# A change to a kernel

A Trainium2 kernel in raw Bass. Each change is traced through the code before it is run; then its result is given, and at the end why.

## The inputs

From the reference program:

~~~python
D_MODEL = 1024
BATCH = 1
SEQ = 256
DEPTH = 1
DEC_BATCH = 8
DEC_SEQ = 4
PAST_LEN = 2048
PAGE_SIZE = 128
D_MIX = D_MODEL
SSD_WIDTH = D_MIX // 2
SSD_HEAD_DIM = 64
SSD_HEADS = SSD_WIDTH // SSD_HEAD_DIM
SSD_GROUPS = 2
HEADS_PER_GROUP = SSD_HEADS // SSD_GROUPS
D_STATE = 128
CONV_W = 4
CONV_DIM = SSD_WIDTH + 2 * SSD_GROUPS * D_STATE
SSD_CHUNK = 128
MLP_WIDTH = D_MIX - SSD_WIDTH
MLP_HEADS = 8
MLP_HEAD_DIM = MLP_WIDTH // MLP_HEADS
MLP_CHUNK = 128
IN_DIM = SSD_WIDTH + CONV_DIM + SSD_HEADS + 2 * MLP_WIDTH
N_EXPERTS = 32
TOP_K = 4
D_FF = D_MODEL
SWIGLU_LIMIT = 7.0
SWIGLU_ALPHA = 1.702
MOE_BLOCK = 128
PLE_DIM = 256
EPS = 1e-6
kernel_name = "hymba_ssd_chunkmlp_moe_step"
~~~

The reference program's inputs, by name, type and shape:

~~~text
x_prompt: float32 [1, 256, 1024]
x_sample: float32 [8, 4, 1024]
state_ssm: float32 [1, 8, 8, 64, 128]
state_conv: float32 [1, 8, 3, 1024]
p_prompt: float32 [1, 1, 256, 256]
p_sample: float32 [1, 8, 4, 256]
norm_mix_g: float32 [1, 1024]
w_in: float32 [1, 1024, 2568]
conv_w: float32 [1, 4, 1024]
conv_b: float32 [1, 1024]
dt_bias: float32 [1, 8]
a_log: float32 [1, 8]
d_skip: float32 [1, 8]
ssd_norm_g: float32 [1, 512]
v_norm_g: float32 [1, 512]
v_norm_b: float32 [1, 512]
w_spatial: float32 [1, 8, 128, 128]
b_spatial: float32 [1, 8, 128]
mlp_out_g: float32 [1, 512]
w_out: float32 [1, 1024, 1024]
norm_moe_g: float32 [1, 1024]
w_router: float32 [1, 1024, 32]
b_router: float32 [1, 32]
w_up: float32 [1, 32, 1024, 2048]
b_up: float32 [1, 32, 2048]
w_down: float32 [1, 32, 1024, 1024]
b_down: float32 [1, 32, 1024]
norm_ple_g: float32 [1, 1024]
w_ple_gate: float32 [1, 1024, 1024]
w_ple_proj: float32 [1, 256, 1024]
norm_final_g: float32 [1024]
~~~

## The kernel

This version passes the check below. Parts that the changes do not touch are left out, as marked.

~~~python
from contextlib import ExitStack
import concourse.bass as bass
from concourse import mybir
ALU = mybir.AluOpType
ACT = mybir.ActivationFunctionType
AX_X = mybir.AxisListType.X
F32 = mybir.dt.float32
BF16 = mybir.dt.bfloat16
I32 = mybir.dt.int32
P = 128
D = 1024
KD = D // P
T_PROMPT, B_S, L_S = 256, 8, 4
T_S = B_S * L_S
T = T_PROMPT + T_S
ROWS = [128, 128, T_S]
TOK = [slice(0, 128), slice(128, 256), slice(256, T)]
NCH = 3
ORDER = (2, 0, 1)
SSD, HEADS, HD, GROUPS, HPG, N_ST = 512, 8, 64, 2, 4, 128
CONV = 1024
MLP, MHEADS, MHD = 512, 8, 64
NE, TOPK, FF = 32, 4, 1024
PLE = 256
CAP = 64
PASSES = -(-T // CAP)
NCOL = PASSES * NE + 2
# ... lines 28 to 30 left out
def plan_psum():
    both = [(c, hf) for c in range(NCH) for hf in range(2)]
    jobs = [("gx", 1, None)]
# ... lines 34 to 43 left out
    jobs += [(("h0T", b), 1, (2, 3, 4, 5)) for b in range(B_S)]
    jobs += [(("st", c), 1, (7, 0)) for c in range(2)]
    jobs += [(("yd", 0), 1, 2), (("yd", 1), 1, 3), ("yo1", 1, 4), (("yd", 2), 1, 5)]
    jobs += [("zuv2", 8, 7)] + [(("ns", 0, t), 4, (2, 3, 4, 5)) for t in range(4)] + [(("v", 0), 1, 6)]
    jobs += [(("ns", 1, t), 4, (0, 1, 2, 3)) for t in range(4)] + [(("v", 1), 1, 7), ("hf", 1, 4)]
    jobs += [(("u", 0), 1, 5), (("u", 1), 1, 6)]
    few = (7, 6, 5)
    jobs += [(("cat", c, 0), 1, (2, 3, 4)) for c in ORDER] + [(("sp", n), 1, few) for n in (2, "a", "b")]
    jobs += [(("wo", 2), 4, 0)] + [(("wo", c, hf), 1, 1 + 2 * c + hf) for c in range(2) for hf in range(2)]
    jobs += [(("cat", c, 1), 1, few) for c in ORDER]
    jobs += [(("mT", 2, 0), 1, 5), (("mT", 2, 1), 1, 6), (("lgT", 2), 1, 7), (("lg", 2), 1, 0)]
    jobs += [(("mT", 0, 0), 1, 1), (("mT", 0, 1), 1, 2), (("lgT", 0), 1, 7), (("lg", 0), 1, 0), (("mT", 1, 0), 1, 5)]
# ... lines 56 to 62 stand in the diff
            place[name] = (list(full), list(free))
            continue
        if not isinstance(bank, int):
# ... lines 66 to 72 left out
def build(nc, I, O):
    PS = plan_psum()
    ctx = ExitStack()
    with ctx:
        def sb(name, shape, dt=F32):
            return ctx.enter_context(nc.sbuf_tensor(name, shape, dt))
        def semaphores(text):
            return {n: ctx.enter_context(nc.semaphore(n)) for n in text.split()}
# ... lines 81 to 84 left out
        ident, upper, strict, ones, negm = (sb(n, [P, P]) for n in ("ident", "upper", "strict", "ones", "negm"))
# ... lines 86 to 105 left out
        npi = sb("npi", [1, 2], I32)
# ... lines 107 to 127 left out
        rdiag, rsb, pbrow = view(6912, NCH, P), view(7296, T), view(7584, 3 * HEADS)[0:1]
# ... lines 129 to 167 left out
        gsel = view(7168, NCH, P)
        aT_flat = aT[:, :, :].rearrange("p k t -> p (k t)")
        xT = aT_flat[:, 0:1024].rearrange("p (x k s) -> p x k s", x=2, k=KD)
        ysb = aT_flat[:, 1024:2048]
        sel = aT_flat[:, 2048:2240].bitcast(BF16).rearrange("p (x c s) -> p x c s", x=2, c=NCH)
        pos_t, gate_t = view(15872, NCH, NCOL), view(16358, NCH, NCOL)
# ... lines 174 to 176 left out
        gselT = view(17620, T)
# ... lines 178 to 196 left out
        w_pg = ring[:, 0:8192].rearrange("p (k n) -> p k n", k=KD)
        N_TILES, UP_TILES, N_BUFS, BODY, MID = 6, 4, 8, 4, 4
        def buf(x, j):
            return (N_TILES * x + j) % N_BUFS
        def nth(q, x, j):
            return (BODY * N_TILES // N_BUFS) * q + (N_TILES * x + j) // N_BUFS + 1
        def tile_of(x, j, n=1):
            r = buf(x, j)
            return ring[:, 4096 * r:4096 * (r + n)] if r < N_TILES else view(7680 + 4096 * (r - N_TILES), 4096 * n)
        def up_cols(x, j, a, hf, n):
            row = tile_of(x, j)[:, 2048 * a:2048 * a + 2048]
            return row.rearrange("p (q h m w) -> p q h m w", h=2, m=2, w=4)[:, :, hf, n, :]
        bank = [ctx.enter_context(nc.psum_tensor(f"bank{b}", [P, 512], F32)) for b in range(8)]
        bup_split = nc.dram_tensor("bup_split", [3, NE, 2 * FF + D], BF16, kind="Internal").ap()
        bank_full = [ctx.enter_context(nc.semaphore(f"bank_full{b}")) for b in range(8)]
        bank_free = [ctx.enter_context(nc.semaphore(f"bank_free{b}")) for b in range(8)]
# ... lines 213 to 219 stand in the diff
            "gm_in pre_ok root_ok xact_ok xdtd_ok xt_full xt_ready y_full y_ok y_out ygs yn_ok yo_ok ysb_ok z_in")
        xbc_in = [ctx.enter_context(nc.semaphore(f"xbc_in{q}")) for q in range(5)]
        x_in = [ctx.enter_context(nc.semaphore(f"x_in{c}")) for c in range(NCH)]
        pw_in = [ctx.enter_context(nc.semaphore(f"pw_in{q}")) for q in range(2)]
        w_full = [ctx.enter_context(nc.semaphore(f"w_full{s}")) for s in range(N_BUFS)]
        s_full = [ctx.enter_context(nc.semaphore(f"s_full{s}")) for s in range(2)]
        s_free = [ctx.enter_context(nc.semaphore(f"s_free{s}")) for s in range(2)]
        SCATTER = [(2, None), (0, 0), (0, 1), (1, 0), (1, 1)]
        S_JOBS = [3, 2]
        S_READS = [4, 2]
        S_BASE = 8
# ... lines 231 to 234 left out
        def stored(eng, name):
            b, _, _, after = PS[name]
            eng.wait_ge(bank_free[b], after)
        def scatter_reads(j):
            return sum(2 if SCATTER[m][0] == 2 else 1 for m in range(j % 2, j + 1, 2))
        def freed(name):
            return bank_free[PS[name][0]]
        PP, PP_BANK = [(2, None), (0, 0), (0, 1), (1, 0), (1, 1)], [3, 5, 6, 7, 0]
# ... lines 243 to 248 stand in the diff
        N_CONST = 9
        CV_ROWS = T_S + (L_S + 3) * B_S
        CH = [(c, hf) for c in range(NCH) for hf in range(2)]
        hs3 = lambda ap: ap.rearrange("p (h d) -> p h d", d=HD)
        def over(ap, shape):
            return ap.unsqueeze(2).to_broadcast(shape)
        block = ctx.enter_context(nc.Block())
        @block.sync
        def _(sp):
# ... lines 258 to 260 left out
            sp.dma_start(h[0:T_S, 2, :], I["x_sample"].rearrange("b s d -> (b s) d")).then_inc(x_in[2], 16)
            w_in = I["w_in"][0].rearrange("(k p) n -> p k n", p=P)
            o = SSD + CONV
            for q, ks in enumerate(XBC_PIECES):
                sp.dma_start(w_xbc[:, ks, :], w_in[:, ks, SSD:o]).then_inc(xbc_in[q], 16)
                if q == 2:
                    with nc.allow_non_contiguous_dma(reason="eight dt columns"):
                        sp.dma_start(w_dt, w_in[:, :, o:o + HEADS]).then_inc(S["dt_in"], 16)
            sp.dma_start(wsp, I["w_spatial"][0].rearrange("h i j -> i h j")).then_inc(S["wsp_in"], 16)
            sp.dma_start(bsn[0:MHEADS, :], I["b_spatial"][0]).then_inc(S["bs_in"], 16)
            sp.dma_start(brow[:, :], I["b_router"][0].partition_broadcast(P)).then_inc(S["brow_in"], 16)
# ... lines 272 to 274 left out
            sp.dma_start(bup_f[:, 512:768], I["b_down"][0].rearrange("e (q n) -> (e q) n", n=256)).then_inc(S["bup_in"], 16)
            sp.dma_start(w_zuv[1], w_in[:, :, o + HEADS:o + HEADS + MLP]).then_inc(S["u_in"], 16)
            sp.dma_start(w_zuv[2], w_in[:, :, o + HEADS + MLP:o + HEADS + 2 * MLP]).then_inc(S["v_in"], 16)
            sp.dma_start(vgb[:, 0, :], I["v_norm_g"][0].partition_broadcast(P)).then_inc(S["vgb_in"], 16)
            sp.dma_start(vgb[:, 1, :], I["v_norm_b"][0].partition_broadcast(P)).then_inc(S["vgb_in"], 16)
            sp.dma_start(wrt[:, :, :], I["w_router"][0].rearrange("(k p) n -> p k n", p=P)).then_inc(S["wrt_in"], 16)
# ... lines 281 to 283 left out
            sp.dma_start(h0, I["state_ssm"][0].rearrange("b h q n -> b (h q) n").rearrange("b (t p) n -> p b t n", p=P))\
              .then_inc(S["h0_in"], 16)
            b, full, _, _ = PS[("xbc", 7)]
            sp.wait_ge(bank_full[b], full)
            sp.dma_start(w_o, I["w_out"][0].rearrange("(k p) n -> p k n", p=P)).then_inc(S["wo_in"], 16)
# ... lines 289 to 295 left out
            def down_rows(ap, j):
                rows = ap.rearrange("(p b) n -> p b n", b=8)
                return rows[:, 4 * j:4 * j + 4, :].rearrange("p b n -> p (b n)")
# ... lines 299 to 332 left out
            def fetch(i, e, x, js=range(N_TILES)):
                for j in js:
                    before, k = (i - 2, j + 4) if j < 2 else (i - 1, j - 2)
                    if k < 3:
                        sp.wait_ge(S["w_used"], 4 * before + k + 2)
                    elif k == 3:
                        sp.wait_ge(S["up_full"], 2 * before + 2)
                    elif k == 4:
                        sp.wait_ge(S["w_used"], 4 * before + 5)
                    else:
                        sp.wait_ge(S["y_full"], before + 2)
                    fetch_tile(e, x, j)
            def fetch_wide(i, e, x, js=(0, 2, 4)):
                for j in js:
                    if j == 0:
                        sp.wait_ge(S["y_full"], i)
                        fetch_pair(e, x, 0)
                    elif j == 2:
                        sp.wait_ge(S["w_used"], 4 * (i - 1) + 3)
                        fetch_pair(e, x, 2)
                    else:
                        sp.wait_ge(S["up_full"], 2 * (i - 1) + 2)
                        fetch_pair(e, x, 4)
            last = NE // BODY - 1
            second = up_rows(I["w_up"][0][1], 2, False).rearrange("p (a n) -> p a n", a=2)
            for a in range(2):
                sp.wait_ge(S["w_used"], a + 1)
                sp.dma_start(tile_of(1, 2)[:, 2048 * a:2048 * a + 2048], second[:, a, :]).then_inc(w_full[buf(1, 2)], 16)
# ... lines 361 to 364 left out
            with sp.Fori(1, last) as q:
                for x in range(BODY):
                    fetch_wide(BODY * q + x, BODY * q + x, x)
            sp.wait_ge(S["npass_ok"], 2)
            n_pass = sp.value_load(npi[0:1, 0:1], min_val=1, max_val=PASSES)
            n_more = sp.value_load(npi[0:1, 1:2], min_val=0, max_val=PASSES - 1)
            with sp.If(n_pass > 1):
                with sp.Fori(0, n_more) as r:
                    for x in range(BODY):
                        fetch_wide(r * NE + BODY * last + x, BODY * last + x, x)
                    with sp.Fori(0, last) as q:
# ... lines 376 to 382 stand in the diff
                sp.dma_start(w_pg[:, 4 * q:4 * q + 4, :], wpg[:, 4 * q:4 * q + 4, :]).then_inc(pw_in[q], 16)
            sp.wait_ge(S["h_ok"], 6)
            sp.dma_start(gfin, I["norm_final_g"].partition_broadcast(P)).then_inc(S["gf_in"], 16)
            ypr = O["y_prompt"].rearrange("a (c p) d -> p (a c) d", p=P)
            for n, c in enumerate(ORDER):
                for hf in ((1,) if c == 1 else (0, 1)):
                    half = slice(512 * hf, 512 * hf + 512)
                    sp.wait_ge(S["yo_ok"], 5 if c == 1 else 2 * n + hf + 1)
                    if c < 2:
                        sp.dma_start(ypr[:, c, half], yout[:, c, half]).then_inc(S["y_out"], 16)
# ... lines 393 to 397 left out
        def _(pool):
# ... lines 399 to 404 left out
            pool.affine_select(out=ident[:, :], in_=ident[:, :], compare_op=ALU.not_equal, fill=1.0,
                               base=0, pattern=[[-1, P]], channel_multiplier=1).then_inc(S["ident_ok"], 1)
# ... lines 407 to 499 left out
            def row_rstd(n):
# ... lines 501 to 507 left out
                for k in range(3):
                    step(pool.tensor_scalar(t, out, v, out, ALU.mult, ALU.mult))
                    last = pool.tensor_scalar(out, t, 1.5, out, ALU.add, ALU.mult)
# ... lines 511 to 525 left out
        def _(pe):
            def open_bank(name):
                b, _, before, _ = PS[name]
# ... lines 529 to 550 left out
            def rows_product(tag, c, w, ks=range(KD), first=True, last=True, src=aT, halves=(0, 1), split=False):
                for hf in ((None,) if c == 2 else halves):
                    name = (tag, 2) if c == 2 else (tag, c, hf)
                    o = open_bank(name) if first else bank[PS[name][0]]
                    sums = 2 if split and c == 2 else 1
                    for k in ks:
                        start, stop = first and k - ks[0] < sums, last and ks[-1] - k < sums
                        for f in ((0, 1) if c == 2 else (hf,)):
                            at = T_S * (2 * (k % sums) + f)
                            out = o[at:at + T_S, :] if c == 2 else o[:, :]
                            mm = pe.matmul(out, src[:, k, TOK[c]], w[:, k, 512 * f:512 * f + 512], start=start, stop=stop)
                    if last:
                        close_bank(name, mm)
                return mm
# ... lines 565 to 589 left out
            pe.wait_ge(S["rdiag_ok"], NCH)
            o = open_bank("rsb")
            for c in range(NCH):
                mm = pe.matmul(o[:, TOK[c]], ones[0:ROWS[c], :], rdiag[0:ROWS[c], c, 0:ROWS[c]], start=True, stop=True)
            close_bank("rsb", mm)
            pe.wait_ge(S["dt_in"], 16)
            o = cleared("dtT")
            for k in range(KD):
# ... lines 598 to 608 stand in the diff
            pe.wait_ge(S["sel8_ok"], 1)
            stored(pe, "dtT")
            o = open_bank("dt")
            for c in range(NCH):
                mm = pe.matmul(o[0:ROWS[c], 8 * c:8 * c + 8], dtT[:, TOK[c]], sel8, start=True, stop=True)
# ... lines 614 to 802 left out
            def out_product(c, hf=None, ks=range(4, 8)):
                if ks[0] == 4 and hf != 1:
                    stored(pe, ("cat", c, 1))
                rows_product("wo", c, w_o, ks, first=False, last=ks[-1] == 7, split=True,
                             halves=(0, 1) if hf is None else (hf,))
# ... lines 808 to 904 left out
            def gather(x):
                for d in range(KD):
                    cols = slice(4 * P * (d // 4) + d % 4, 4 * P * (d // 4 + 1), 4)
                    out = bank[2][:, CAP * d:CAP * d + CAP]
                    pe.matmul(out, mbs[0:96, cols], sel[0:96, x, 2, :], start=True, stop=False)
                    for c in range(2):
                        for t in range(3):
                            mm = pe.matmul(out, mbf[:, c, t, cols], sel[:, x, c, :], start=False,
                                           stop=(c == 1 and t == 2))
                mm.then_inc(S["xt_full"], 1)
            pe.sem_inc(S["y_full"], 1)
            for sem in s_full:
                pe.sem_inc(sem, S_BASE)
# ... lines 918 to 935 stand in the diff
                for j in range(UP_TILES):
                    if first and j == 2:
                        pe.wait_ge(S["xt_ready"], 2)
                    pe.wait_ge(w_full[buf(x, j)], landed(q, x, j))
                    row_first = first and j == 0
                    for n, a in ((0, 0), (1, 0), (0, 1), (1, 1)) if row_first else ((0, 0), (0, 1), (1, 0), (1, 1)):
                        for hf in range(2):
                            mm = pe.matmul(bank[n][CAP * hf:CAP * hf + CAP, :], xT[:, odd, 2 * j + a, :],
# ... lines 944 to 946 left out
                        if j == 3 and a == 1:
                            mm.then_inc(S["up_full"], 1)
                    if j < 3:
                        mm.then_inc(S["w_used"], 1)
                    if add_before and j < 3:
# ... lines 952 to 977 stand in the diff
                              b_down3[:, 512 * hf:512 * hf + 512], start=True, stop=False)
                pe.wait_ge(S["a0_free"], i + 2)
                for k in range(8):
# ... lines 981 to 988 stand in the diff
                                       start=False, stop=(k == 7))
                    if k == 7:
# ... lines 991 to 993 left out
            for x in range(BODY):
                expert(0, x, x == 2, x == 0)
            with pe.Fori(1, MID) as q:
                for x in range(BODY):
                    expert(q, x, x % 2 == 0)
            pe.wait_ge(S["pr_in"], 48)
            pe.wait_ge(S["up_free"], 2 * BODY * MID + 1)
# ... lines 1001 to 1004 left out
            pe.wait_ge(S["a0_free"], BODY * MID + 1)
            pe.wait_ge(S["a1_free"], 3 * PAIRS + 1)
            for j in range(2):
                pe.wait_ge(s_free[j], S_READS[j] * (PAIRS - 1) + S_BASE)
            pe.wait_ge(S["pt_free"], 2)
            for (c, hf), b in zip(PP, PP_BANK):
                for k in range(2):
                    for f in ((0, 1) if c == 2 else (hf,)):
                        out = bank[b][T_S * f:T_S * f + T_S, :] if c == 2 else bank[b][:, :]
                        mm = pe.matmul(out, pT[:, k, TOK[c]], w_pp[:, k, 512 * f:512 * f + 512],
                                       start=(k == 0), stop=(k == 1))
                mm.then_inc(S["pp_full"], 1)
# ... lines 1017 to 1049 stand in the diff
                    mm = pe.matmul(o[:, 0:256], aT[:, k, TOK[1]], w_pg[:, k, 512 + 256 * n:768 + 256 * n],
                                   start=(k == 0), stop=(k == KD - 1))
                close_bank(("pg", 1, 1 + n), mm)
        @block.scalar
        def _(act):
# ... lines 1055 to 1059 left out
            act.dma_start(grow[0:KD, :], I["norm_mix_g"][0].rearrange("(k p) -> k p", p=P)).then_inc(S["g_in"], 16)
            act.dma_start(prow[0:24, :], I["state_conv"][0].rearrange("b k n -> (b k) n")).then_inc(S["par_in"], 16)
            act.dma_start(prow[24:28, :], I["conv_w"][0]).then_inc(S["par_in"], 16)
            act.dma_start(prow[28:29, :], I["conv_b"]).then_inc(S["par_in"], 16)
            act.dma_start(prow[29:30, 0:SSD], I["ssd_norm_g"]).then_inc(S["par_in"], 16)
# ... lines 1065 to 1073 stand in the diff
                act.activation(scratch, src, ACT.Square, accum_out=sums).then_inc(S[sem], 1)
            act.wait_ge(S["vinit"], 1)
            for c in range(NCH):
# ... lines 1077 to 1080 left out
            act.activation(rsb, o[:, 0:T], ACT.Copy).then_inc(freed("rsb"), 1)
            o = filled(act, "dtT")
            act.activation(dtT, o[:, 0:T], ACT.Copy).then_inc(freed("dtT"), 1)
            o = filled(act, "par")
            act.wait_ge(freed("par"), PS["par"][2] + 2)
            act.activation(xps[:, :, 0:3, :],
                           o[:, 0:32 * KD].rearrange("p (k n) -> p k n", k=KD)[:, :, 0:24]
                           .rearrange("p k (b j) -> p k j b", b=B_S), ACT.Copy).then_inc(freed("par"), 1)
# ... lines 1089 to 1092 left out
            def first_tap(t):
                stored(act, ("xbc", t))
                for out, src in zip(conv_out(t), (xp[:, t, 0:T_PROMPT], xps[:, t, 0:L_S, :])):
                    act.activation(out, src, ACT.Identity, bias=pf[:, t, 4:5], scale=pf[:, t, 0:1]).then_inc(S["tap_ok"], 1)
# ... lines 1097 to 1101 left out
            act.activation(aneg, pb[:, HEADS:2 * HEADS], ACT.Exp).then_inc(S["anexp"], 1)
# ... lines 1103 to 1113 left out
            act.activation(eac, acum, ACT.Exp).then_inc(S["eac_ok"], 1)
# ... lines 1115 to 1212 left out
            def half_squares(hf):
                stored(act, ("wo", 1, hf))
                half = slice(512 * hf, 512 * hf + 512)
                squares(rem[:, 1, half], h[:, 1, half], (ss_o, ss_f2)[hf][:, 1:2], "hss", 2 + hf)
            def part(n, k):
# ... lines 1218 to 1223 left out
                else:
                    act.wait_ge(S["r1_ok"], n + 1)
                    r1 = slice(T_S, 2 * T_S) if c == 2 else r
                    act.activation(mbs[r1, :] if c == 2 else mbf[:, c, 1, :], rem[r1, c, :], ACT.Copy).then_inc(S["m2_ok"], 1)
            def logits_out(c):
                o = filled(act, ("lgT", c))
                act.activation(lgs[:, TOK[c]], o[:, 0:ROWS[c]], ACT.Copy).then_inc(freed(("lgT", c)), 1)
            def gate_exp(n):
# ... lines 1232 to 1234 left out
                act.activation(ex[r, c, 0:NE], lgt[r, c, 0:NE], ACT.Exp, bias=top4[r, c, 7:8]).then_inc(S["gex"], 1)
# ... lines 1236 to 1246 left out
            act.activation(aT[:, 0:4, TOK[1]], o[:, :].rearrange("p (k t) -> p k t", k=4), ACT.Copy).then_inc(freed(("mT", 1, 0)), 1)
            act.activation(rs_m[:, 0:1], ss_x[:, 1:2], ACT.Sqrt)
            half_squares(1)
            act.wait_ge(S["hss"], 4)
# ... lines 1251 to 1254 left out
            part(1, 1)
            part(2, 1)
            for n in range(NCH):
# ... lines 1258 to 1283 stand in the diff
                for x in range(BODY):
                    expert(q, x)
            for k in range(2):
                act.wait_ge(S["pt_full"], k + 1)
                act.activation(pT[:, k, :], bank[k][:, 0:T], ACT.Copy).then_inc(S["pt_free"], 1)
            act.wait_ge(S["pp_full"], 5)
            for hf in range(2):
                act.activation(pp[0:T_S, 2, 512 * hf:512 * hf + 512], bank[PP_BANK[0]][T_S * hf:T_S * hf + T_S, :], ACT.Copy)\
# ... lines 1292 to 1303 stand in the diff
            act.wait_ge(S["rs_p_ok"], 1)
            for hf in range(2):
                half = slice(512 * hf, 512 * hf + 512)
                act.wait_ge(S["pg_sum"], hf + 1)
                act.activation(pgs[0:T_S, 2, half], pgs[0:T_S, 2, half], ACT.Sigmoid, scale=rs_p[0:T_S, 2:3])\
                   .then_inc(S["pg_sig"], 1)
            act.wait_ge(S["rs_p_ok"], 2)
            act.wait_ge(S["fss"], 3)
            def gate_0(hf):
                o = filled(act, ("pg", 0, hf))
                act.activation(pgs[:, 0, 512 * hf:512 * hf + 512], o[:, :], ACT.Sigmoid, scale=rs_p[:, 0:1])\
                   .then_inc(freed(("pg", 0, hf)), 1)
            def row_end(n, hf):
                c = ORDER[n]
                r = slice(0, ROWS[c])
                half = slice(512 * hf, 512 * hf + 512)
                act.wait_ge(S["hfin"], 2 * n + hf + 1)
# ... lines 1321 to 1327 left out
            def last_gate(n):
                o = filled(act, ("pg", 1, n))
                piece = PIECES[n]
                act.activation(pgs[:, 1, piece], o[:, 0:piece.stop - piece.start], ACT.Sigmoid, scale=rs_p[:, 1:2])\
                   .then_inc(freed(("pg", 1, n)), 1)
            def last_squares(n):
                act.wait_ge(S["hfin"], 5 + n)
# ... lines 1335 to 1342 left out
            act.wait_ge(S["fin_ss"], 7)
# ... lines 1344 to 1350 left out
        def _(dve):
# ... lines 1352 to 1361 left out
            def rstd(out, sums, total, sem=None):
# ... lines 1363 to 1368 left out
                for n in range(3):
# ... lines 1370 to 1374 left out
                    last = stt(out, t, 1.5, out, ALU.add, ALU.mult)
# ... lines 1376 to 1390 left out
            def turned(tag, g, order):
                for c, hf in order:
                    o = filled(dve, (tag, c, hf))
                    n = ROWS[c]
                    tt(aT[:, 4 * hf:4 * hf + 4, TOK[c]], o[:, 0:4 * n].rearrange("p (k t) -> p k t", k=4),
                       over(pf[:, 4 * hf:4 * hf + 4, g], [P, 4, n]), ALU.mult).then_inc(freed((tag, c, hf)), 1)
# ... lines 1397 to 1416 left out
            def convolve(t):
# ... lines 1418 to 1421 left out
                last = [0, 0]
# ... lines 1423 to 1535 left out
            _, _, before, _ = PS["yos"]
# ... lines 1537 to 1695 left out
            def places(p, cs=slice(0, NCH)):
                return put(ts(pos_t[:, cs, NE * p:NE * p + NE], prk[:, cs, 0:NE], float(-1 - CAP * p), None, ALU.add))
            def choose_bias(x, i):
                dve.tensor_copy(chosen[:, x, :], one_hot[:, bass.ds(i, 1)].to_broadcast([96, CAP])).then_inc(S["oh_ok"], 1)
            def pick(x, i):
                at = pos_t[:, :, bass.ds(i, 1)].to_broadcast([P, NCH, CAP])
                tt(sel[:, x, :, :], iota[:, :].unsqueeze(1).to_broadcast([P, NCH, CAP]), at, ALU.is_equal)\
                    .then_inc(S["sel_ok"], 1)
# ... lines 1704 to 1758 left out
            def gathered(x, n):
                dve.wait_ge(S["xt_full"], n + 1)
                tt(xT[:, x, :, :], bank[2][:, :].rearrange("p (k s) -> p k s", k=KD), over(gmoe[:, :], [P, KD, CAP]),
                   ALU.mult).then_inc(S["xt_ready"], 1)
            dve.wait_ge(S["gm_in"], 32)
            for hf in range(2):
                ks = slice(4 * hf, 4 * hf + 4)
                dve.wait_ge(S["xt_full"], hf + 1)
                tt(xT[:, 0, ks, :], bank[XT0_BANKS[hf]][:, 0:4 * CAP].rearrange("p (k s) -> p k s", k=4),
                   over(gmoe2[:, ks], [P, 4, CAP]), ALU.mult).then_inc(S["xt_ready"], 1)
# ... lines 1769 to 1774 left out
            tt(sel[:, 0, 0:2, :], iota[:, :].unsqueeze(1).to_broadcast([P, 2, CAP]),
               pos_t[:, 0:2, 0:1].to_broadcast([P, 2, CAP]), ALU.is_equal).then_inc(S["sel_ok"], 1)
# ... lines 1777 to 1780 left out
            dve.tensor_copy(npi[:, 1:2], npf[0:1, 5:6]).then_inc(S["npass_ok"], 1)
            dve.tensor_copy(npi[:, 0:1], npf[0:1, 6:7]).then_inc(S["npass_ok"], 1)
            for n, c in enumerate(ORDER):
                r = slice(0, ROWS[c])
                dve.wait_ge(S["gex"], n + 1)
# ... lines 1786 to 1795 left out
            def add_pair(m):
                for j, (c, hf) in enumerate(SCATTER):
                    r = slice(0, ROWS[c])
                    dve.wait_ge(s_full[j % 2], S_JOBS[j % 2] * m + j // 2 + 1 + S_BASE)
                    for n, f in enumerate((hf,) if c < 2 else (0, 1)):
                        part = h[r, c, 512 * f:512 * f + 512]
                        at = T_S * f if c == 2 else 0
# ... lines 1803 to 1815 stand in the diff
                    dve.wait_ge(S["up_full"], 2 * i + 1 + n)
                    cols = bank[n][:, :].rearrange("p (f two) -> p f two", two=2)
                    half = slice(256 * n, 256 * n + 256)
                    ts(sg[:, half], cols[:, :, 0], LIMIT, None, ALU.min).then_inc(S["g_ready"], 1)
                    ts(sl[:, half], cols[:, :, 1], LIMIT, -LIMIT, ALU.min, ALU.max).then_inc(S["up_free"], 1)
                    dve.wait_ge(S["up_free"], 2 * i + 2 + n)
                    stt(sl[:, half], sl[:, half], 1.0, sg[:, half], ALU.add, ALU.mult).then_inc(S["gl_ok"], 1)
# ... lines 1823 to 1831 stand in the diff
                for x in range(BODY):
                    expert(q, x, x % 2 == 0)
            dve.wait_ge(S["pp_full"], 5)
            for c, hf, b in ((0, 0, PP_BANK[1]), (1, 0, PP_BANK[3]), (1, 1, PP_BANK[4])):
# ... lines 1836 to 1853 stand in the diff
            rstd(rs_p[:, 0:2], ss_p[:, 0:2], D, "rs_p_ok")
            def gated(n, halves=(0, 1)):
                c = ORDER[n]
                r = slice(0, ROWS[c])
                for hf in halves:
                    half = slice(512 * hf, 512 * hf + 512)
# ... lines 1860 to 1864 left out
                    tt(h[r, c, half], h[r, c, half], pgs[r, c, half], ALU.add).then_inc(S["hfin"], 1)
            def final(n):
                c = ORDER[n]
                r = slice(0, ROWS[c])
                dve.wait_ge(S["fin_ss"], 2 * n + 2)
                step(tt(ss_f[:, c:c + 1], ss_f[:, c:c + 1], ss_f2[:, c:c + 1], ALU.add))
                rstd(rs_f[:, c:c + 1], ss_f[:, c:c + 1], D)
                for hf in range(2):
                    half = slice(512 * hf, 512 * hf + 512)
# ... lines 1874 to 1876 left out
            for hf in range(2):
                half = slice(512 * hf, 512 * hf + 512)
                dve.tensor_copy(pgs[0:T_S, 2, half], o[T_S * hf:T_S * hf + T_S, :]).then_inc(freed(("pg", 2)), 1)
            for hf in range(2):
                half = slice(512 * hf, 512 * hf + 512)
                dve.wait_ge(freed(("pg", 2)), PS[("pg", 2)][2] + 1 + hf)
# ... lines 1883 to 1886 left out
            dve.wait_ge(S["gf_in"], 16)
# ... lines 1888 to 1937 left out
~~~

## The check

Each version is built for the chip and then run in the instruction-level simulator with its race detector on. The run must end, and the outputs must be finite and agree with the reference within bounds. A version can fail by a data race, a semaphore race, a deadlock, NaN or inf, wrong values, a read of memory that it has not written, or a refusal by the build. The simulator fills memory that was never written with NaN and refuses most reads of bytes that still belong to an earlier tile.

## Change 1, to the kernel above

~~~diff
--- before.py
+++ after.py
@@ -56,7 +56,7 @@
     jobs += [("pos", 4, 6), (("mT", 1, 1), 1, 7), (("lgT", 1), 1, 3), (("lg", 1), 1, 4), ("pos1", 3, 3), ("end_moe", 0, None)]
     jobs += [(("nT", 2, 0), 1, 2), (("nT", 2, 1), 1, 4), (("nT", 0, 0), 1, 7), (("nT", 0, 1), 1, 5)]
     jobs += [(("nT", 1, 0), 1, 6), (("nT", 1, 1), 1, 0)]
-    jobs += [(("pg", 2), 2, 3)] + [(("pg", *ch), 1, b) for ch, b in (((0, 0), 1), ((0, 1), 2), ((1, 0), 4), ((1, 1), 5), ((1, 2), 6))]
+    jobs += [(("pg", 2), 2, 2)] + [(("pg", *ch), 1, b) for ch, b in (((0, 0), 1), ((0, 1), 3), ((1, 0), 4), ((1, 1), 5), ((1, 2), 6))]
     place, full, free, turn = {}, [0] * 8, [0] * 8, {}
     for name, reads, bank in jobs:
         if name == "end_moe":
@@ -213,7 +213,7 @@
         S = semaphores(
             "a_ok ach act_ready bias_in oh_ok oh_tab aex_ok anexp a0_free a0_full a1_free a1_full bmask_ok brow_in bs_in bup_in "
             "bup_parts bup_stored cmask_ok consts conv_ok cv_out dec_in dt_in sel8_ok dtabs dtadd dtexp dtln "
-            "eac_ok fin_ss fss g_ok g_ready gex gf_in gl_ok g_in rdiag_ok rs_ok zuv_ok tap_ok nac_ok rsg_ok rsv_ok vz_ok pbr_in h0_in h0t_used hf_out hfin hss ident_ok idle_ok "
+            "eac_ok fin_ss fss g_ok g_ready gex gf_in gl_ok g_in rdiag_ok rs_ok zuv_ok tap_ok nac_ok rsg_ok rsv_ok vz_ok last_in h0_in h0t_used hf_out hfin hss ident_ok idle_ok "
             "lexp m1_ok m2_ok m3_ok m_ok mask_ok mix_done mix_ok mss h_ok ngm_ok npass_ok "
             "ns_out pads par_in pch pg_sig pg_sum pp_free pp_full pr_in pt_free pt_full r1_ok rs_p_ok rso_ok sel0_ok sel_ok sig_ready sumsq tables "
             "u_in up_free up_full v_in v_out vch vgb_in vinit vn_ok w_used wmask wo_half wo_in wrt_in wrt_ok wsp_in "
@@ -243,6 +243,7 @@
         PAIRS = BODY * MID // 2
         BANK_END = PS["end_moe"]
         LAST_BANK = [5, 6, 0, 1, 3]
+        LAST_JOBS, LAST_ORDER = [1, 2, 0, 3, 4], (0, 2, 1)
         XT0_BANKS = (2, 5)
         PIECES = [slice(0, 512), slice(512, 768), slice(768, 1024)]
         XBC_PIECES = [slice(0, 1), slice(1, 2), slice(2, 4), slice(4, 6), slice(6, 8)]
@@ -376,7 +377,14 @@
                         for x in range(BODY):
                             fetch_wide(r * NE + NE + BODY * q + x, BODY * q + x, x)
             for x in range(BODY):
-                (fetch_wide if x < 2 else fetch)(n_more * NE + BODY * last + x, BODY * last + x, x)
+                if x < 2:
+                    fetch_wide(n_more * NE + BODY * last + x, BODY * last + x, x)
+                else:
+                    fetch(n_more * NE + BODY * last + x, BODY * last + x, x, range(N_TILES if x == 2 else N_TILES - 1))
+            final = down_rows(I["w_down"][0][NE - 1], 1).rearrange("p (a n) -> p a n", a=2)
+            sp.wait_ge(S["up_full"], n_more * (2 * NE) + 2 * NE - 2)
+            sp.dma_start(tile_of(3, 5)[:, 0:2048], final[:, 0, :]).then_inc(w_full[buf(3, 5)], 16)
+            sp.dma_start(tile_of(3, 5)[:, 2048:4096], final[:, 1, :]).then_inc(S["last_in"], 16)
             sp.wait_ge(S["up_full"], n_pass * (2 * NE))
             wpg = I["w_ple_gate"][0].rearrange("(k p) n -> p k n", p=P)
             for q in range(2):
@@ -598,11 +606,10 @@
                 at = T_S * (k % 4)
                 mm = pe.matmul(o[at:at + HEADS, 0:T], w_dt[:, k, :], aT[:, k, :], start=(k < 4), stop=(k >= 4))
             close_bank("dtT", mm)
-            pe.wait_ge(S["par_in"], 16 * 7)
+            pe.wait_ge(S["par_in"], 16 * 10)
             o = open_bank("par")
             for k in range(KD):
                 pe.transpose(o[:, 32 * k:32 * k + 32], prow[0:32, k * P:(k + 1) * P], ident[0:32, 0:32])
-            pe.wait_ge(S["pbr_in"], 16 * 3)
             mm = pe.matmul(o[:, 256:256 + 3 * HEADS], ones[0:1, :], pbrow, start=True, stop=True)
             close_bank("par", mm)
             project_xbc((0,), range(4, 8))
@@ -918,18 +925,28 @@
             def landed(q, x, j):
                 in_halves = buf(x, j) == buf(1, 2) and not (isinstance(q, int) and (q, x) == (0, 0))
                 return 16 * (nth(q, x, j) + (1 if in_halves else 0))
-            def scatter(m, jobs):
+            def scatter(m, jobs, slots=slice(0, 2 * CAP), waited=False):
                 for j in jobs:
                     c, hf = SCATTER[j]
                     before = scatter_reads(j - 2) if j >= 2 else 0
-                    pe.wait_ge(s_free[j % 2], S_READS[j % 2] * m + before + S_BASE)
+                    if not waited:
+                        pe.wait_ge(s_free[j % 2], S_READS[j % 2] * m + before + S_BASE)
                     o = bank[5 + j % 2]
                     for f in ((hf,) if c < 2 else (0, 1)):
-                        mm = pe.matmul(o[:, :] if c < 2 else o[T_S * f:T_S * f + T_S, :], gselT[:, TOK[c]],
-                                       ysb[:, 512 * f:512 * f + 512], start=True, stop=True)
+                        mm = pe.matmul(o[:, :] if c < 2 else o[T_S * f:T_S * f + T_S, :], gselT[slots, TOK[c]],
+                                       ysb[slots, 512 * f:512 * f + 512], start=True, stop=True)
                     mm.then_inc(s_full[j % 2], 1)
-            def expert(q, x, add_before, first=False):
+            def turn_selection(gates, places):
+                pe.wait_ge(S["g_ok"], gates)
+                pe.wait_ge(S["a1_free"], places)
+                for c in range(NCH):
+                    mm = pe.transpose(bank[7][:, TOK[c]], gsel[0:ROWS[c], c, :], ident[0:ROWS[c], 0:ROWS[c]])
+                mm.then_inc(S["a1_full"], 1)
+            def expert(q, x, add_before, first=False, end=False):
                 i, m, odd = BODY * q + x, 2 * q + x // 2, x % 2
+                single, final = end and x == BODY - 2, end and x == BODY - 1
+                places = 3 * m + odd + (1 if final else 0)
+                turns = 1 if odd or single else 0
                 if not first:
                     up_bias(i, odd)
                 pe.wait_ge(S["xt_ready"], 1 if first else i + 2)
@@ -952,26 +969,35 @@
                         if j == 0:
                             pe.wait_ge(S["ysb_ok"], 4 * (m - 1) + 5)
                         scatter(m - 1, ((0, 1), (2, 3), (4,))[j])
-                pe.wait_ge(S["sel_ok"], i + 2)
-                if first:
-                    pe.wait_ge(S["m3_ok"], 3)
-                gather(1 - odd)
-                if odd:
-                    pe.wait_ge(S["g_ok"], i + 1)
-                    pe.wait_ge(S["a1_free"], 3 * m + 2)
-                    for c in range(NCH):
-                        mm = pe.transpose(bank[7][:, TOK[c]], gsel[0:ROWS[c], c, :], ident[0:ROWS[c], 0:ROWS[c]])
-                    mm.then_inc(S["a1_full"], 1)
-                for n in range(2):
+                    if final and j < 3:
+                        if j == 0:
+                            pe.wait_ge(S["ysb_ok"], 4 * m + 3)
+                            pe.wait_ge(s_free[0], S_READS[0] * m + S_BASE)
+                        scatter(m, ((1,), (2, 3), (4,))[j], slice(0, CAP))
+                        if j == 0:
+                            scatter(m, (0,), slice(0, CAP), waited=True)
+                        if j == 2:
+                            turn_selection(i + 2, places + 1)
+                if not final:
+                    pe.wait_ge(S["sel_ok"], i + 2)
+                    if first:
+                        pe.wait_ge(S["m3_ok"], 3)
+                    gather(1 - odd)
+                    if odd or single:
+                        turn_selection(i + 1, places + 1)
+                def turn_act(n):
                     if n == 0:
                         pe.wait_ge(S["a0_free"], i + 1)
                     else:
-                        pe.wait_ge(S["a1_free"], 3 * m + 2 * odd + 1)
+                        pe.wait_ge(S["a1_free"], places + turns + 1)
                     pe.wait_ge(S["act_ready"], 2 * i + 2 + n)
                     for b in range(2):
                         mm = pe.transpose(bank[7 if n else 3][:, b * P:(b + 1) * P],
                                           act_h[:, 256 * n + b:256 * n + 256:2], ident[:, :])
                     mm.then_inc(S["a1_full"] if n else S["a0_full"], 1)
+                turn_act(0)
+                if not final:
+                    turn_act(1)
                 pe.wait_ge(S["ysb_ok"], 2 * i + 1)
                 for hf in range(2):
                     pe.matmul(bank[4][CAP * hf:CAP * hf + CAP, :], chosen[:, odd, :],
@@ -981,8 +1007,12 @@
                     t, b = divmod(k, 4)
                     if b == 0:
                         pe.wait_ge(w_full[buf(x, UP_TILES + t)], landed(q, x, UP_TILES + t))
+                    if final and k == 6:
+                        pe.wait_ge(S["last_in"], 16)
                     if k == 2:
-                        pe.wait_ge(S["a1_free"], 3 * m + 2 * odd + 2)
+                        if final:
+                            turn_act(1)
+                        pe.wait_ge(S["a1_free"], places + turns + 2)
                     for hf in range(2):
                         mm = pe.matmul(bank[4][CAP * hf:CAP * hf + CAP, :], actT[:, b, t, :],
                                        tile_of(x, UP_TILES + t)[:, 1024 * b + 512 * hf:1024 * b + 512 * hf + 512],
@@ -1017,33 +1047,48 @@
             pe.wait_ge(S["pp_free"], 6)
             pe.wait_ge(S["npass_ok"], 2)
             n_pass = pe.value_load(npi[0:1, 0:1], min_val=1, max_val=PASSES)
-            with pe.Fori(MID, n_pass * (NE // BODY)) as q:
+            n_more = pe.value_load(npi[0:1, 1:2], min_val=0, max_val=PASSES - 1)
+            with pe.Fori(MID, n_more * (NE // BODY) + (NE // BODY - 1)) as q:
                 for x in range(BODY):
                     expert(q, x, x % 2 == 0)
-            pe.wait_ge(S["xt_ready"], n_pass * NE + 2)
+            for x in range(BODY):
+                expert(n_more * (NE // BODY) + (NE // BODY - 1), x, x % 2 == 0, end=True)
             pe.wait_ge(S["up_free"], n_pass * (2 * NE) + 1)
             for j in range(2):
-                pe.wait_ge(s_free[j], n_pass * (NE // 2 * S_READS[j]) - S_READS[j] + S_BASE)
+                pe.wait_ge(s_free[j], n_pass * (NE // 2 * S_READS[j]) + S_BASE)
+            pe.wait_ge(S["a1_free"], n_pass * (3 * NE // 2) + 2)
             pe.wait_ge(S["ysb_ok"], n_pass * (2 * NE) + 1)
-            for j, ((c, hf), b) in enumerate(zip(SCATTER, LAST_BANK)):
+            for j in LAST_JOBS:
+                (c, hf), b = SCATTER[j], LAST_BANK[j]
                 for f in ((hf,) if c < 2 else (0, 1)):
-                    mm = pe.matmul(bank[b][:, :] if c < 2 else bank[b][T_S * f:T_S * f + T_S, :], gselT[:, TOK[c]],
-                                   ysb[:, 512 * f:512 * f + 512], start=True, stop=True)
+                    half = slice(CAP * f, CAP * f + CAP)
+                    mm = pe.matmul(bank[b][:, :] if c < 2 else bank[b][T_S * f:T_S * f + T_S, :], gselT[half, TOK[c]],
+                                   ysb[half, 0:512], start=True, stop=True)
                 mm.then_inc(s_full[j % 2], 1)
-            for n, c in enumerate(ORDER):
+            def turn_last(n):
+                c = LAST_ORDER[n]
                 pe.wait_ge(S["h_ok"], 2 * n + 2)
                 transposed(("nT", c, 0), h, c)
                 transposed(("nT", c, 1), h, c, 4)
-            for c in ORDER:
+            def rows_turned(c):
                 stored(pe, ("nT", c, 0))
                 stored(pe, ("nT", c, 1))
-                if c == 2:
-                    pe.wait_ge(pw_in[0], 16)
-                    rows_product("pg", 2, w_pg, range(4), last=False, split=True)
-                    pe.wait_ge(pw_in[1], 16)
-                    rows_product("pg", 2, w_pg, range(4, 8), first=False, split=True)
-                else:
-                    rows_product("pg", c, w_pg, halves=(0, 1) if c == 0 else (0,))
+            turn_last(0)
+            turn_last(1)
+            stored(pe, ("nT", 0, 0))
+            pe.wait_ge(pw_in[0], 16)
+            pe.wait_ge(S["h_ok"], 5)
+            rows_product("pg", 0, w_pg, range(4), last=False, halves=(0,))
+            turn_last(2)
+            rows_product("pg", 0, w_pg, range(4), last=False, halves=(1,))
+            rows_turned(2)
+            rows_product("pg", 2, w_pg, range(4), last=False, split=True)
+            rows_turned(0)
+            pe.wait_ge(pw_in[1], 16)
+            rows_product("pg", 2, w_pg, range(4, 8), first=False, split=True)
+            rows_product("pg", 0, w_pg, range(4, 8), first=False)
+            rows_turned(1)
+            rows_product("pg", 1, w_pg, halves=(0,))
             for n in range(2):
                 o = open_bank(("pg", 1, 1 + n))
                 for k in range(KD):
@@ -1065,9 +1110,9 @@
             act.dma_start(prow[29:30, SSD:D], I["mlp_out_g"]).then_inc(S["par_in"], 16)
             act.dma_start(prow[30:31, :], I["norm_moe_g"]).then_inc(S["par_in"], 16)
             act.dma_start(prow[31:32, :], I["norm_ple_g"]).then_inc(S["par_in"], 16)
-            act.dma_start(pbrow[:, 0:HEADS], I["dt_bias"]).then_inc(S["pbr_in"], 16)
-            act.dma_start(pbrow[:, HEADS:2 * HEADS], I["a_log"]).then_inc(S["pbr_in"], 16)
-            act.dma_start(pbrow[:, 2 * HEADS:], I["d_skip"]).then_inc(S["pbr_in"], 16)
+            act.dma_start(pbrow[:, 0:HEADS], I["dt_bias"]).then_inc(S["par_in"], 16)
+            act.dma_start(pbrow[:, HEADS:2 * HEADS], I["a_log"]).then_inc(S["par_in"], 16)
+            act.dma_start(pbrow[:, 2 * HEADS:], I["d_skip"]).then_inc(S["par_in"], 16)
             def squares(scratch, src, sums, sem, n):
                 if n:
                     act.wait_ge(S[sem], n)
@@ -1258,26 +1303,36 @@
                 gate_exp(n)
             for sem in (S["a0_free"], S["a1_free"], S["ysb_ok"]):
                 act.sem_inc(sem, 1)
-            def expert(q, x):
+            def expert(q, x, end=False):
                 i, m, odd = BODY * q + x, 2 * q + x // 2, x % 2
+                single, final = end and x == BODY - 2, end and x == BODY - 1
+                places = 3 * m + odd + (1 if final else 0)
+                turns = 1 if odd or single else 0
+                def selection_out():
+                    act.wait_ge(S["a1_full"], places + 1)
+                    act.activation(gselT, bank[7][:, 0:T], ACT.Copy).then_inc(S["a1_free"], 1)
+                if final:
+                    selection_out()
                 act.wait_ge(S["act_ready"], 2 * i + 1)
                 for n in range(2):
                     act.wait_ge(S["g_ready"], 2 * i + 1 + n)
                     act.activation(sq[:, 256 * n:256 * n + 256], sg[:, 256 * n:256 * n + 256], ACT.Sigmoid,
                                    scale=ALPHA).then_inc(S["sig_ready"], 1)
-                if odd:
-                    act.wait_ge(S["a1_full"], 3 * m + 2)
-                    act.activation(gselT, bank[7][:, 0:T], ACT.Copy).then_inc(S["a1_free"], 1)
+                if single or odd and not final:
+                    selection_out()
                 act.wait_ge(S["y_full"], i + 1)
                 act.wait_ge(S["a0_full"], i + 1)
                 act.activation(actT[:, 0:2, :, :].rearrange("p f a s -> p (f a s)"), bank[3][:, 0:2 * P], ACT.Copy)\
                    .then_inc(S["a0_free"], 1)
-                act.wait_ge(S["a1_full"], 3 * m + 2 * odd + 1)
+                act.wait_ge(S["a1_full"], places + turns + 1)
                 act.activation(actT[:, 2:4, :, :].rearrange("p f a s -> p (f a s)"), bank[7][:, 0:2 * P], ACT.Copy)\
                    .then_inc(S["a1_free"], 1)
                 act.wait_ge(S["y_full"], i + 2)
-                act.activation(ysb[CAP * odd:CAP * odd + CAP, 0:512], bank[4][0:CAP, :], ACT.Copy)\
-                   .then_inc(S["ysb_ok"], 1)
+                if final:
+                    act.activation(ysb[0:CAP, 0:512], bank[4][0:CAP, :], ACT.Copy).then_inc(S["ysb_ok"], 1)
+                else:
+                    act.activation(ysb[CAP * odd:CAP * odd + CAP, 0:512], bank[4][0:CAP, :], ACT.Copy)\
+                       .then_inc(S["ysb_ok"], 1)
             for x in range(BODY):
                 expert(0, x)
             with act.Fori(1, MID) as q:
@@ -1292,12 +1347,14 @@
                    .then_inc(S["pp_free"], 1)
             act.activation(pp[:, 0, 512:], bank[PP_BANK[2]][:, :], ACT.Copy).then_inc(S["pp_free"], 1)
             act.wait_ge(S["npass_ok"], 2)
-            n_pass = act.value_load(npi[0:1, 0:1], min_val=1, max_val=PASSES)
-            with act.Fori(MID, n_pass * (NE // BODY)) as q:
+            n_more = act.value_load(npi[0:1, 1:2], min_val=0, max_val=PASSES - 1)
+            with act.Fori(MID, n_more * (NE // BODY) + (NE // BODY - 1)) as q:
                 for x in range(BODY):
                     expert(q, x)
+            for x in range(BODY):
+                expert(n_more * (NE // BODY) + (NE // BODY - 1), x, end=True)
             jt = view(3072, D)
-            for n, c in enumerate(ORDER):
+            for n, c in enumerate(LAST_ORDER):
                 r = slice(0, ROWS[c])
                 act.wait_ge(S["h_ok"], 2 * n + 2)
                 squares(jt[r, :], h[r, c, :], ss_p[r, c:c + 1], "fss", n)
@@ -1803,13 +1860,18 @@
                         before = scatter_reads(j - 2) if j >= 2 else 0
                         dve.wait_ge(s_free[j % 2], S_READS[j % 2] * m + before + n + S_BASE)
                         tt(part, part, bank[5 + j % 2][at:at + ROWS[c], :], ALU.add).then_inc(s_free[j % 2], 1)
-            def expert(q, x, add_before):
+            def expert(q, x, add_before, final=False):
                 i, m, odd = BODY * q + x, 2 * q + x // 2, x % 2
-                pick(1 - odd, i + 1)
-                choose_bias(1 - odd, i + 1)
+                if not final:
+                    pick(1 - odd, i + 1)
+                    choose_bias(1 - odd, i + 1)
                 dve.wait_ge(S["sel_ok"], i + 1)
                 tt(gsel[:, :, CAP * odd:CAP * odd + CAP], sel[:, odd, :, :],
                    gate_t[:, :, bass.ds(i, 1)].to_broadcast([P, NCH, CAP]), ALU.mult).then_inc(S["g_ok"], 1)
+                if final:
+                    tt(gsel[:, :, 0:CAP], sel[:, odd, :, :],
+                       gate_t[:, :, bass.ds(i, 1)].to_broadcast([P, NCH, CAP]), ALU.mult).then_inc(S["g_ok"], 1)
+                    add_pair(m)
                 if add_before:
                     add_pair(m - 1)
                 for n in range(2):
@@ -1823,9 +1885,14 @@
                     dve.wait_ge(S["gl_ok"], 2 * i + 1 + n)
                     dve.wait_ge(S["sig_ready"], 2 * i + 1 + n)
                     tt(act_h[:, half], sl[:, half], sq[:, half], ALU.mult).then_inc(S["act_ready"], 1)
-                gathered(1 - odd, i + 2)
+                if not final:
+                    gathered(1 - odd, i + 2)
                 dve.wait_ge(S["y_full"], i + 2)
-                dve.tensor_copy(ysb[CAP * odd:CAP * odd + CAP, 512:1024], bank[4][CAP:2 * CAP, :]).then_inc(S["ysb_ok"], 1)
+                if final:
+                    dve.tensor_copy(ysb[CAP:2 * CAP, 0:512], bank[4][CAP:2 * CAP, :]).then_inc(S["ysb_ok"], 1)
+                else:
+                    dve.tensor_copy(ysb[CAP * odd:CAP * odd + CAP, 512:1024], bank[4][CAP:2 * CAP, :])\
+                       .then_inc(S["ysb_ok"], 1)
             for x in range(BODY):
                 expert(0, x, x == 2)
             with dve.Fori(1, MID) as q:
@@ -1836,18 +1903,27 @@
                 dve.tensor_copy(pp[:, c, 512 * hf:512 * hf + 512], bank[b][:, :]).then_inc(S["pp_free"], 1)
             dve.wait_ge(S["npass_ok"], 2)
             n_pass = dve.value_load(npi[0:1, 0:1], min_val=1, max_val=PASSES)
-            with dve.Fori(MID, n_pass * (NE // BODY)) as q:
+            n_more = dve.value_load(npi[0:1, 1:2], min_val=0, max_val=PASSES - 1)
+            with dve.Fori(MID, n_more * (NE // BODY) + (NE // BODY - 1)) as q:
                 for x in range(BODY):
                     expert(q, x, x % 2 == 0)
-            for j, ((c, hf), b) in enumerate(zip(SCATTER, LAST_BANK)):
-                r = slice(0, ROWS[c])
-                dve.wait_ge(s_full[j % 2], n_pass * (NE // 2 * S_JOBS[j % 2]) - S_JOBS[j % 2] + j // 2 + 1 + S_BASE)
+            for x in range(BODY):
+                expert(n_more * (NE // BODY) + (NE // BODY - 1), x, x % 2 == 0, x == BODY - 1)
+            def add_last(j):
+                (c, hf), b = SCATTER[j], LAST_BANK[j]
+                r = slice(0, ROWS[c])
+                dve.wait_ge(s_full[j % 2], n_pass * (NE // 2 * S_JOBS[j % 2]) + j // 2 + 1 + S_BASE)
                 for f in ((hf,) if c < 2 else (0, 1)):
                     part = h[r, c, 512 * f:512 * f + 512]
                     at = T_S * f if c == 2 else 0
                     tt(part, part, bank[b][at:at + ROWS[c], :], ALU.add).then_inc(S["h_ok"], 1)
-            turned("nT", 7, [(c, hf) for c in ORDER for hf in range(2)])
-            dve.wait_ge(S["fss"], 1)
+            for j in LAST_JOBS[0:3]:
+                add_last(j)
+            turned("nT", 7, [(0, 0)])
+            for j in LAST_JOBS[3:5]:
+                add_last(j)
+            turned("nT", 7, [(2, 0), (2, 1), (0, 1), (1, 0), (1, 1)])
+            dve.wait_ge(S["fss"], 2)
             rstd(rs_p[:, 2:3], ss_p[:, 2:3], D, "rs_p_ok")
             dve.wait_ge(S["fss"], 3)
             dve.wait_ge(S["rs_p_ok"], 1)
~~~

### Trace

1. Hunks in order.
   - Plan: `("pg", 2)` moves to bank 2 and `("pg", 0, 1)` to bank 3.
   - Semaphores: `pbr_in` becomes `last_in`. New `LAST_JOBS = [1, 2, 0, 3, 4]` and `LAST_ORDER = (0, 2, 1)`. `LAST_BANK = [5, 6, 0, 1, 3]` is kept.
   - SP: the last expert's tile 5 comes in two halves, on `w_full[7]` and `last_in`.
   - PE head: `par_in` is awaited at 160.
   - PE experts: `scatter` takes `slots`/`waited`; `turn_selection`, `turn_act`, `single` and `final` are new. Expert 30's half of the last pair is scattered during expert 31.
   - PE tail: last jobs with 64-row operands, then a new order of nT and pg.
   - ACT: the three `pbrow` loads use `par_in`; `expert` gains `end`; squares follow `LAST_ORDER`.
   - DVE: `final` branches, `add_last`, and `turned` in a new order.

2. `par_in`: seven increments existed (state_conv, conv_w, conv_b, ssd_norm_g, mlp_out_g, norm_moe_g, norm_ple_g). Three more give 160, and 160 needs all ten DMAs to land in full. Both `prow` and `pbrow` are covered before they are read.

3. Last weight tile. `buf(3, 5)` = 23 % 8 = 7, last used by (2, 3), expert 30's fourth up tile. SP waits for `up_full` at 62 with n_more = 0, which is both banks' j = 3 increments of expert 30 (2·31). That equals `2 * before + 2` with before = 30 in `fetch`. The first half adds 16 to `w_full[7]`, as a whole tile would; the second adds 16 to `last_in`. PE reads k = 4, 5 from columns 0:2048 and k = 6, 7 after `pe.wait_ge(S["last_in"], 16)`. The halves match b = 0, 1 and b = 2, 3.

4. `a1_free`/`a1_full` counts, n_pass = 1, base 1.
   - Middle odd expert: places 3m+1, turns 1, so the waits are 3m+2, 3m+3, 3m+4, as before. Even: 3m+1 and 3m+2, as before.
   - Expert 30 (m = 15): places 45, turns 1. Selection waits 46; ACT raises free to 47; `turn_act(1)` waits 47; k = 2 waits 48.
   - Expert 31: places 47. Selection waits 48, ACT takes `a1_full` 48, free is 49; `turn_act(1)` waits 49; k = 2 waits 50.
   - The tail waits for 48 + 2 = 50. All agree.

5. Could the last pair deadlock? PE at j = 0 needs `ysb_ok` at 4·15+3 = 63, which is 1 + 2·31, raised by ACT and DVE at the end of expert 30. `s_free[0]` needs 60 + 8, met by `add_pair(14)` in DVE's expert 30. DVE in expert 31 raises `g_ok` to 33 before `add_pair(15)`, so `turn_selection(i + 2, ...)` = 33 is met. ACT's early `selection_out()` waits for PE's transposes at j = 2, which need nothing that ACT does later. No cycle appears.

6. Could `gsel` or `ysb` be overwritten early? DVE's write of `gsel` in expert 31 follows its wait for `y_full` at 32 in expert 30, raised by PE after expert 30's transposes. The TensorE page says matmuls start and complete in program order. The final `ysb` writes wait for `y_full` at 33, behind scatter(15). After them `ysb[0:64, 0:512]` and `ysb[64:128, 0:512]` hold the two halves of y, and both halves of `gsel` carry expert 31, so `gselT[half]` with `ysb[half, 0:512]` is the right product.

7. Row tiles at 0 and 64 in the last jobs: job 0 writes bank 5 at partitions 0–31 and then 32–63, from different row tiles. Those are different quadrants, and the PSUM page's measured collision between row tiles is for one bank × quadrant. The other jobs put one row tile in each bank.

8. Removed wait `xt_ready` at `n_pass * NE + 2`: it guarded DVE's read of bank 2 after the extra gather. `final` makes no gather, and expert 31 itself waits for `xt_ready` at 33 before its up products, which covers the last read. Closed.

9. `s_full` in the last jobs: PE order 1, 2, 0, 3, 4. `s_full[0]` rises for jobs 2, 0, 4. `add_last(2)` waits for base + 2, reached only when job 0 is also done; then `add_last(0)` waits for base + 1. Later than needed, but job 2's data is there. `s_full[1]` rises for 1 and 3, matching +1 and +2.

10. `h_ok` by DVE: job 1 gives 1, job 2 gives 2, job 0 gives 3 and 4, job 3 gives 5, job 4 gives 6. `turn_last(n)` waits for 2, 4, 6 for c = 0, 2, 1. The rows of `h` are therefore complete in each case.

11. Are the PSUM banks also free at those counts? `turn_last(0)` passes at `h_ok` 2, when DVE has read only bank 6 (job 1) and bank 0 (job 2). It calls `transposed(("nT", 0, 0), h, c)`, into bank 7, then `transposed(("nT", 0, 1), h, c, 4)`. The plan has `(("nT", 0, 1), 1, 5)`: bank 5. `LAST_BANK[0]` is 5, so job 0's result for c = 2 lies there at partitions 0–63. DVE's `add_last(0)` reads it third, giving `h_ok` 3 and 4.

12. Could another wait close this? PE's earlier `s_free` waits concern reads made before the last jobs. `add_last` raises only `h_ok`, not `bank_free[5]`, so a plan wait in `open_bank` (its body is left out) has no increment from that read to wait for. No `stored` stands between the two `transposed` calls; `stored(pe, ("nT", 0, 0))` comes later. In the old order job 0 was read first, and c = 0 waited for 4, so bank 5 was already read.

13. So four transposes for 128 rows write bank 5 while DVE may read partitions 0–63 of it. PE has four transposes into bank 7 first, which makes an intact read possible in time but orders nothing. The PSUM page calls a TensorE write against a VectorE read of the same bank and quadrant a collision.

14. Remaining banks.
   - nT(2) in 2 and 4: bank 4's readers raised `ysb_ok`, awaited at 65.
   - `("pg", 0, 0)` in bank 1 follows `h_ok` 5, after job 3's read.
   - `("pg", 0, 1)` in bank 3 follows `turn_last(2)` at `h_ok` 6, after job 4's read.
   - nT(1) in 6 and 0 follows `h_ok` 6.
   - `("pg", 2)` in bank 2 follows `rows_turned(2)`.
   
   Only bank 5 lacks an order. `fss` at 2 for c = 2 matches `LAST_ORDER`.

15. Forecast: the expert counts balance, and the run should reach the tail. There the write of `("nT", 0, 1)` to bank 5 and DVE's read of job 0 from bank 5 have no order on any schedule, so the race detector should report it before any value is compared. The residual doubt is the unprinted bodies of `open_bank` and `transposed`.

Verdict before the run: it fails with a data race (chance of passing: 7 in 100).

### Result

The version failed with a data race.

~~~text
PsumBankConflict: PSUM bank conflict (core 0): PE WRITE(bank5) and the earlier DVE READ(bank5) both use PSUM bank 5, partitions 0-31, and nothing orders them: the earlier instruction is DVE instruction #889 and engine PE is only synchronized with DVE instructions through #888.
Prior Instruction I-6864 : DVE TensorTensor wait:S[s_full0]>=R[DVE_tmp_6861] out=[dt.float32@h_set+2048:[[3072, 32], [1, 512]]] in=[dt.float32@h_set+2048:[[3072, 32], [1, 512]], dt.float32@bank5_set:[[512, 32], [1, 512]]] op=AluOpType.add  update:S[h_ok]++1
Current Instruction I-4261 :  PE Matmult wait:S[bank_free5]>=21 out=[dt.float32@bank5_set:[[512, 128], [1, 128]]] in=[dt.float32@ident_set:[[128, 128], [1, 128]], dt.float32@h_set+512:[[3072, 128], [1, 128]]] start_tensor_calc=True stop_tensor_calc=True is_transpose=True tile_size=(128, 128) tile_position=(0, 0) 
~~~

## Trying a fix

Steps 11 to 13 found this fault. PE's `is_transpose=True` write to `bank5` is `("nT", 0, 1)`, second half of `h` for chunk 0; DVE's #889 is `add_last(0)` raising `h_ok` to 3. `turn_last(0)` waits for 2, so PE knows DVE only through #888. Exchanging `("nT", 0, 1)` with `("nT", 1, 0)` in the plan cures it.

~~~diff
--- before.py
+++ after.py
@@ -55,6 +55,6 @@
     jobs += [(("mT", 0, 0), 1, 1), (("mT", 0, 1), 1, 2), (("lgT", 0), 1, 7), (("lg", 0), 1, 0), (("mT", 1, 0), 1, 5)]
     jobs += [("pos", 4, 6), (("mT", 1, 1), 1, 7), (("lgT", 1), 1, 3), (("lg", 1), 1, 4), ("pos1", 3, 3), ("end_moe", 0, None)]
-    jobs += [(("nT", 2, 0), 1, 2), (("nT", 2, 1), 1, 4), (("nT", 0, 0), 1, 7), (("nT", 0, 1), 1, 5)]
-    jobs += [(("nT", 1, 0), 1, 6), (("nT", 1, 1), 1, 0)]
+    jobs += [(("nT", 2, 0), 1, 2), (("nT", 2, 1), 1, 4), (("nT", 0, 0), 1, 7), (("nT", 0, 1), 1, 6)]
+    jobs += [(("nT", 1, 0), 1, 5), (("nT", 1, 1), 1, 0)]
     jobs += [(("pg", 2), 2, 2)] + [(("pg", *ch), 1, b) for ch, b in (((0, 0), 1), ((0, 1), 3), ((1, 0), 4), ((1, 1), 5), ((1, 2), 6))]
     place, full, free, turn = {}, [0] * 8, [0] * 8, {}
~~~

At `h_ok` 2 job 1's read of bank 6 is done, so `("nT", 0, 1)` may write it. Bank 5 is next written by `("nT", 1, 0)`, after `h_ok` 6 and so after job 0's read. Each bank keeps one nT job with one DVE read before its `pg` job, so the counts stay. The order of reads also holds. The remaining risk is a later fault in the tail that this one hid. Chance of passing: 85 in 100.

The patched version passed the check.

The patched version passed in the simulator and was not run on a chip. It cures the fault by exchanging the two banks, adds no wait and gives up no part of the change; no other place needs mending. "Each bank keeps one nT job with one DVE read before its `pg` job" holds for the two exchanged banks, 5 and 6, and for banks 2 and 4, but banks 1 and 3 have only a `pg` job there, and banks 7 and 0 only an nT job. That the counts stay also rests on the left-out lines of `plan_psum`; the passing run agrees with it.

## Why change 1 failed

The deciding rule is the PSUM page's: a TensorE write and a VectorE read on one bank and quadrant at once collide. By that page, an overlap raises `PSUM_COLLISION` and mostly gives the reader wrong data. Without an overlap, job 0's result can still be overwritten before it is read. Before the change, chunk 0's transposes waited for `h_ok` 4, after both reads of job 0.

The trace in hindsight. The forecast was right, and steps 11 to 13 decided it. Step 12 rested on the left-out body of `open_bank`, and step 15 also on that of `transposed`; the message's printed wait and source settle both doubts. The recounted `a1_free` (50), `ysb_ok` (65) and `s_free` (68) values hold. The failing run stops at this conflict, so it says nothing about later accesses; the patched version keeps the expert counts unchanged and passes.

To carry over. When the order of the last reads is changed but their counting semaphore is kept, recount which banks each threshold now proves read, and compare them with the banks written behind that wait.
